# A change to a kernel

A Trainium2 kernel in Tile for eight cores. Each change is traced through the code before it is run; then its result is given, and at the end why.

## The inputs

From the reference program:

~~~python
D_MODEL = 1024
BATCH = 1
SEQ = 512
DEPTH = 2
LRU_WIDTH = D_MODEL
LRU_BLOCKS = 8
LRU_BLOCK = LRU_WIDTH // LRU_BLOCKS
CONV_WIDTH = 4
LRU_C = 8.0
FOX_HEADS = 16
FOX_HEAD_DIM = D_MODEL // FOX_HEADS
FOX_WIDTH = FOX_HEADS * FOX_HEAD_DIM
FOX_BLOCK = 128
MLSTM_HEADS = 8
MLSTM_HEAD_DIM = D_MODEL // MLSTM_HEADS
MLSTM_WIDTH = MLSTM_HEADS * MLSTM_HEAD_DIM
MLSTM_CHUNK = 64
N_BRANCHES = 3
PEER_HEADS = 8
PEER_TOPK = 16
N_KEYS = 128
N_EXPERTS = N_KEYS * N_KEYS
PEER_QDIM = 256
PEER_HALF = PEER_QDIM // 2
PEER_BLOCK = 64
NORM_EPS = 1e-6
IN_SIZES = (LRU_WIDTH, 3 * FOX_WIDTH, FOX_HEADS, 3 * MLSTM_WIDTH, 2 * MLSTM_HEADS, MLSTM_WIDTH, N_BRANCHES * D_MODEL)
IN_COLS = LRU_WIDTH + 3 * FOX_WIDTH + FOX_HEADS + 3 * MLSTM_WIDTH + 2 * MLSTM_HEADS + MLSTM_WIDTH + N_BRANCHES * D_MODEL
kernel_name = 'hybrid_rglru_fox_mlstm_peer'
~~~

The reference program's inputs, by name, type and shape, before any split over the cores:

~~~text
x: bfloat16 [1, 512, 1024]
norm1_w: bfloat16 [2, 1024]
w_in: bfloat16 [2, 1024, 11296]
lru_conv_w: bfloat16 [2, 4, 1024]
lru_conv_b: bfloat16 [2, 1024]
lru_wa: bfloat16 [2, 8, 128, 128]
lru_ba: bfloat16 [2, 1024]
lru_wx: bfloat16 [2, 8, 128, 128]
lru_bx: bfloat16 [2, 1024]
lru_lambda: bfloat16 [2, 1024]
fox_fgate_b: bfloat16 [2, 16]
mlstm_igate_b: bfloat16 [2, 8]
mlstm_fgate_b: bfloat16 [2, 8]
mlstm_norm_w: bfloat16 [2, 1024]
merge_gate_b: bfloat16 [2, 3072]
w_br_lru: bfloat16 [2, 1024, 1024]
w_br_fox: bfloat16 [2, 1024, 1024]
w_br_mlstm: bfloat16 [2, 1024, 1024]
w_out: bfloat16 [2, 1024, 1024]
norm2_w: bfloat16 [2, 1024]
peer_wq: bfloat16 [2, 1024, 2048]
peer_subkeys1: bfloat16 [2, 128, 128]
peer_subkeys2: bfloat16 [2, 128, 128]
peer_u: bfloat16 [2, 16384, 1024]
peer_v: bfloat16 [2, 16384, 1024]
final_norm_w: bfloat16 [1024]
~~~

## The kernel

This version passes the check below. Parts that the changes do not touch are left out, as marked.

~~~python
from contextlib import ExitStack
import concourse.bass as bass
from concourse import mybir
from concourse.kernels.custom_comms.mesh import tile_mesh_allgather_device, tile_mesh_alltoall_device
BF = mybir.dt.bfloat16
F16 = mybir.dt.float16
F32 = mybir.dt.float32
U32 = mybir.dt.uint32
ALU = mybir.AluOpType
AF = mybir.ActivationFunctionType
AX = mybir.AxisListType
G8 = [list(range(8))]
EPS = 1e-6
NEG = -3.0e38
C3 = ("core_a", "core_b", "hbm")
def input_shard_spec():
    return {
        "lru_conv_w": (None, None, C3),
        "lru_conv_b": (None, C3),
        "lru_wa": (None, C3, None, None),
        "lru_ba": (None, C3),
        "lru_wx": (None, C3, None, None),
# ... lines 23 to 31 left out
def kernel(tc, ins, outs):
    nc = tc.nc
    V, A, PE, GP, SP = nc.vector, nc.scalar, nc.tensor, nc.gpsimd, nc.sync
    pid = SP.partition_id()
    pidv = V.partition_id()
    NLE, EXPT, GELU = "natural_log_exp_and_others", "exp_and_others", "gelu_apprx_tanh_and_others"
    HF = [slice(0, 32), slice(32, 64)]
    with (
# ... lines 40 to 43 left out
        tc.tile_pool(name="dr", bufs=1, space=bass.MemoryType.DRAM) as dp,
        tc.manual_schedule(engines={mybir.EngineType.PE, mybir.EngineType.Activation, mybir.EngineType.SP}),
    ):
        def mm_ps(name, dt=F32):
            return pp.tile([128, 512 if dt == F32 else 1024], dt, name=name, tag="mm")
        def sm_ps(name, dt=F32):
            return pp.tile([128, 512 if dt == F32 else 1024], dt, name=name, tag="sm")
        BUFS = {"E1": 3, "P": 2, "PT": 2, "Et": 2}
        def tl(name, shape, dt, tag):
            return ap_.tile(list(shape), dt, name=name, tag=tag, bufs=BUFS.get(tag, 1))
        def big(name, shape=(128, 8, 1024), dt=BF):
            return wp.tile(list(shape), dt, name=name, tag="big", bufs=5)
        def after(dma, inst):
            tc.add_manual_dep(dma.ins, inst.ins.name,
                              mybir.DependencyInfo(mybir.DependencyClass.Sync, mybir.DependencyReason.SCHED_ONLY),
                              reason="order")
        def preload(s):
            A.preload_act_table_set(s)
# ... lines 62 to 70 left out
        rows = cp.tile([128, 128], BF, name="rows")
# ... lines 72 to 74 left out
        SEG = dict(lru=0, fq=1024, fk=2048, fv=3072, mq=4112, mk=5136, mv=6160, mo=7200,
                   g0=8224, g1=9248, g2=10272)
        WO = {s: i * 128 for i, s in enumerate(("lru", "fq", "fk", "mq", "mk", "mo", "g0", "g1", "g2", "fv", "mv", "g"))}
        def load_win(l):
            wt = wp.tile([128, 8 * 1568], BF, name=f"win{l}", tag="win")
# ... lines 80 to 85 left out
            wgl = cp.tile([128, 8, 32], BF, name=f"wgl{l}", tag="wgl")
            def ld(s, m):
                d = SP.dma_start(out=v[s], in_=wl[:, :, bass.ds(SEG[s] + pid * 128, 128)])
                if m is not None:
                    after(d, m)
            def first(m=None):
                for o, c in ((0, 4096), (16, 7184)):
                    d = SP.dma_start(out=wgl[:, :, o:o + 16], in_=wl[:, :, c:c + 16])
                    if m is not None:
                        after(d, m)
                ld("lru", m)
                ld("fq", m)
                for a, nme in enumerate(("lru_wa", "lru_wx")):
                    SP.dma_start(out=wax[:, a, :], in_=ins[nme][l, 0])
                if l:
                    for s in ("fk", "fv", "mv"):
                        ld(s, m)
            V.memset(v["g"], 0.0)
            def gate_cols():
                wg = v["g"]
                for c, off in ((0, bass.ds(2 * pidv, 1)), (32, bass.ds(1 + 2 * pidv, 1)),
                               (64, bass.ds(24 + pidv, 1)), (96, bass.ds(16 + pidv, 1))):
                    V.tensor_copy(wg[:, :, c:c + 3], wgl[:, :, off].broadcast_to([128, 8, 3]))
            def rest(m=None, j=0):
                for s in (("mq", "mk", "mo"), ("g0", "g1", "g2"))[j] if l else ("fk", "mq", "mk", "fv", "mv", "mo", "g0", "g1", "g2"):
                    ld(s, m)
# ... lines 112 to 124 left out
        gbb = cp.tile([128, 2], BF, name="gbb")
# ... lines 126 to 129 left out
        identh = cp.tile([128, 128], F16, name="identh")
        identb = cp.tile([128, 128], BF, name="identb")
# ... lines 132 to 135 left out
        onesb = cp.tile([128, 128], BF, name="onesb")
        V.memset(onesb[:], 1.0)
        maskb = cp.tile([128, 128], F16, name="maskb")
# ... lines 139 to 141 left out
        mask01 = cp.tile([128, 128], F16, name="mask01")
# ... lines 143 to 145 left out
        iota = cp.tile([128, 128], F16, name="iota")
# ... lines 147 to 152 left out
        self_ = cp.tile([128, 3, 128], BF, name="selrows")
# ... lines 154 to 158 left out
        selcol = cp.tile([128, 2], BF, name="selcol")
# ... lines 160 to 163 left out
        one11 = cp.tile([128, 1], F32, name="one11")
        V.memset(one11[:], 1.0)
        epsc = cp.tile([128, 1], F32, name="epsc")
        V.memset(epsc[:], EPS)
        oms = cp.tile([128, 128], BF, name="oms")
        V.memset(oms[:], 1.0 / 1024)
        identf = cp.tile([128, 128], F32, name="identf")
        V.tensor_copy(identf[:], identh[:])
        tiny = cp.tile([128, 1], F32, name="tiny")
        V.memset(tiny[:], 1e-37)
        mk = cp.tile([128, 4], F32, name="mk")
# ... lines 175 to 177 left out
        diag = cp.tile([128, 128], BF, name="diag")
        ones256 = onesb[:, 0:1].broadcast_to([128, 256])
        PTV = (0, 2, 3)
        def bass_pair(t, base):
            return [t[:, base:base + 128], t[:, base + 256:base + 384]]
        ssq = cp.tile([128, 12], F32, name="ssq")
        junk = tl("junk", [128, 2, 1024], BF, "D4")
        def stat(i):
            if i % 2 == 0:
                A.activation(junk[:, 0, :], x_sb[:, i, :], AF.Square, accum_out=ssq[:, i:i + 1])
            else:
                V.tensor_tensor_reduce(junk[:, 1, :], x_sb[:, i, :], x_sb[:, i, :], 1.0, 0.0, ALU.mult, ALU.add,
                                       ssq[:, i:i + 1])
        def scale(i):
            A.activation(ssq[:, 4 + i:5 + i], ssq[:, i:i + 1], AF.Ln, bias=epsc[:], scale=1.0 / 1024)
            A.activation(ssq[:, 8 + i:9 + i], ssq[:, 4 + i:5 + i], AF.Exp, scale=-0.5)
            V.tensor_scalar(xs[:, i, :], x_sb[:, i, :], ssq[:, 8 + i:9 + i], None, ALU.mult)
# ... lines 195 to 197 left out
        with tc.manual_schedule(engines={mybir.EngineType.DVE}):
# ... lines 199 to 207 left out
            cols = cp.tile([128, 128], F32, name="cols")
# ... lines 209 to 225 left out
            gb = cp.tile([128, 2], F32, name="gb")
            A.copy(gb[:], gbb[:])
            half = cp.tile([128, 16], F32, name="half")
# ... lines 229 to 235 left out
            lamt = cp.tile([128, 12], F32, name="lamt")
# ... lines 237 to 242 left out
            kk = cp.tile([128, 4], F32, name="kk")
            V.tensor_scalar(kk[:, 0:2], lamt[:, 8:10], 4.0, None, ALU.mult)
            V.tensor_scalar(kk[:, 2:4], lamt[:, 8:10], -4.0, None, ALU.mult)
            tsel = cp.tile([128, 16], F32, name="tsel")
            V.tensor_reduce(tsel[:], sel[:, :, :, 0], axis=AX.X, op=ALU.add)
            tselh = cp.tile([128, 16], F16, name="tselh")
            V.tensor_copy(tselh[:], tsel[:])
            hmask = cp.tile([128, 8], F32, name="hmask")
            V.tensor_reduce(hmask[:], sel[:, :, :, 0].rearrange("p t h -> p h t"), axis=AX.X, op=ALU.add)
        taps = cp.tile([128, 2, 4, 128], F16, name="taps")
# ... lines 253 to 255 left out
        xT = cp.tile([128, 8, 64], F32, name="xT")
        def own_x():
            xop = sm_ps("xop", BF)
            for k in range(8):
                PE.transpose(xop[:, k * 64:(k + 1) * 64], xo[:, k * 128:(k + 1) * 128], identb[0:64, 0:64])
            V.tensor_copy(xT[:].rearrange("p k t -> p (k t)"), xop[:, 0:512])
        class Rms:
            def __init__(self, wcol, out, sl=slice(0, 64)):
                self.wcol, self.out, self.sl, self.n = wcol, out, sl, sl.stop - sl.start
            def pre(self, ks=slice(0, 8)):
                n, sl = self.n, self.sl
                if ks.start == 0:
                    self.sq = tl("sq", [128, 8, 64], BF, "mhh")
                    self.xw = tl("xw", [128, 8, 64], F32, "mh")
                A.activation(self.sq[:, ks, 0:n], xT[:, ks, sl], AF.Square)
                V.tensor_tensor(self.xw[:, ks, 0:n], xT[:, ks, sl],
                                self.wcol[:, ks].unsqueeze(2).broadcast_to([128, ks.stop - ks.start, n]), ALU.mult)
            def mm(self):
                n = self.n
                ps = sm_ps("rms")
                for k in range(8):
                    PE.matmul(ps[:, 0:n], lhsT=oms[:], rhs=self.sq[:, k, 0:n], start=(k == 0), stop=(k == 7))
                rs = tl("rs", [128, 2, 64], F32, "rs")
                A.activation(rs[:, 0, 0:n], ps[:, 0:n], AF.Ln, bias=epsc[:])
                A.activation(rs[:, 1, 0:n], rs[:, 0, 0:n], AF.Exp, scale=-0.5)
                V.tensor_tensor(self.out, self.xw[:, :, 0:n], rs[:, 1:2, 0:n].broadcast_to([128, 8, n]), ALU.mult)
        UT = wp.tile([128, 16, 8, 128], BF, name="UT")
        def load_u(l, i):
            return SP.dma_start(out=UT[:, i].rearrange("p k e -> p (k e)"),
                                in_=ins["peer_u"][l][i * 128:(i + 1) * 128, :])
        class Ustream:
            def __init__(self, end, od):
                self.i, self.end, self.od = 0, end, od
            def go(self, n, eng=None):
                m = None
                for _ in range(n):
                    if self.i >= self.end:
                        return m
                    i = self.od[self.i]
                    utp = mm_ps("utp", BF)
                    for k in range(8):
                        m = PE.transpose(utp[:, k * 128:(k + 1) * 128], UT[:, i, k, :], identb[:])
                    on_v = i % 2 == 0 if eng is None else eng == "v"
                    (V.tensor_copy if on_v else A.copy)(UT[:, i].rearrange("p k e -> p (k e)"), utp[:])
                    self.i += 1
                return m
        def parts(t):
            return [t[:, o:o + 1536].rearrange("p (r s t) -> p r s t", r=8, s=3) for o in (0, 1536)]
        def a2a(o, i):
            tile_mesh_alltoall_device(tc, o.rearrange("p r s t -> p r (s t)"), i.rearrange("p r s t -> p r (s t)"),
                                      replica_groups=G8)
        class Mixer:
# ... lines 308 to 339 left out
            def proj(self, seg, h):
                ps = mm_ps("proj")
                for k in range(8):
                    m = PE.matmul(ps[:, 0:256], lhsT=self.w[seg][:, k, :], rhs=self.xnT[:, k, 256 * h:256 * h + 256],
                                  start=(k == 0), stop=(k == 7))
                self.last = m
                return ps[:, 0:256]
            def hs(self, h):
                return slice(256 * h, 256 * h + 256)
            def p_lru(self, h):
                A.copy(self.zp[:, 3 + 256 * h:259 + 256 * h], self.proj("lru", h))
            def p_g(self, h):
                A.activation(self.gz[:, self.hs(h)], self.proj("g", h), AF.Identity, bias=gb[:, self.l:self.l + 1])
            def p_fq(self, h):
                A.activation(self.fqT[:, self.hs(h)], self.proj("fq", h), AF.Copy, scale=0.125)
            def p_fk(self, h):
                V.tensor_copy(self.fkT[:, self.hs(h)], self.proj("fk", h))
            def p_mq(self, h):
                A.activation(self.mqT[:, self.hs(h)], self.proj("mq", h), AF.Copy, scale=128.0 ** -0.5)
            def p_mk(self, h):
                V.tensor_copy(self.mkT[:, self.hs(h)], self.proj("mk", h))
            def p_v(self, i):
                vps = mm_ps("vps")
                for k in range(8):
                    self.vm = PE.matmul(vps[:, 0:256], lhsT=self.xnT[:, k, i * 128:(i + 1) * 128], rhs=self.w["v"][:, k, :],
                              start=(k == 0), stop=(k == 7))
                V.tensor_copy(self.vx[:, i, 0:256], vps[:, 0:256])
            def slot(self, s, h):
                return (self.sA if s < 3 else self.sB)[:, :, s % 3, HF[h]]
            def tok(self, apx):
                return apx.rearrange("p (r j) -> p r j", r=8)
            def p_gate(self, b, h):
                A.activation(self.slot((1, 2, 5)[b], h), self.tok(self.proj(f"g{b}", h)), AF.Identity, bias=hgb(self.l, b), scale=0.5)
            def p_og(self, h):
                og = self.og[:, self.hs(h)]
                A.activation(og, self.proj("mo", h), AF.Tanh, scale=0.5)
                V.tensor_scalar(og, og, 1.0, hnw(self.l), ALU.add, ALU.mult)
            def g_chain(self, h):
                g, hs = self.grow, self.hs(h)
                gz = self.gz[:, hs]
                t = self.og[:, hs]
                A.activation(t, gz, AF.Abs)
                A.activation(t, t, AF.Exp, scale=-1.0)
                A.activation(t, t, AF.Ln, bias=one11[:])
                V.scalar_tensor_tensor(t, gz, 0.0, t, ALU.min, ALU.subtract)
                V.tensor_tensor_scan(g[:, 3, hs], ones256, t, 0.0 if h == 0 else g[:, 3, 255:256], ALU.mult, ALU.add)
            def g_fix(self, h):
                hs = self.hs(h)
                V.tensor_copy(self.grow[96:99, 3, hs], self.gz[96:99, hs])
                f, t = self.grow[:, 3, hs], self.og[:, hs]
                hm = self.lrx[:, hs].bitcast(BF)
                V.tensor_copy(hm[:, 0:256], f)
                V.scalar_tensor_tensor(t, hm[:, 0:256], mk[:, 2:3], f, ALU.mult, ALU.add)
                V.tensor_copy(hm[:, 256:512], t)
                V.scalar_tensor_tensor(self.cmb[:, hs], hm[:, 256:512], mk[:, 3:4], t, ALU.mult, ALU.add)
            def conv(self, h):
                cv = self.cv[h] = mm_ps("cv")
                for k in range(4):
                    PE.matmul(cv[:, 0:256], lhsT=taps[:, self.l, k, :], rhs=self.zp[:, k + 256 * h:k + 256 * h + 256],
                              start=(k == 0), stop=(k == 3))
            def lru_gates(self, h):
                hs = self.hs(h)
                A.activation(self.xch[:, hs], self.cv[h][:, 0:256], AF.Identity, bias=cvec(0, self.l))
                rp = self.rp[h] = mm_ps("rp")
                PE.matmul(rp[:, 0:256], lhsT=self.w["wa"], rhs=self.xch[:, hs], start=True, stop=True)
                PE.matmul(rp[:, 256:512], lhsT=self.w["wx"], rhs=self.xch[:, hs], start=True, stop=True)
            def lru_act(self, h):
                l, hs, lr, rp = self.l, self.hs(h), self.lr, self.rp[h]
                t3, l0, l1, l2 = self.lrx[:, hs], lr[:, 0, hs], lr[:, 1, hs], lr[:, 2, hs]
                A.activation(l0, rp[:, 0:256], AF.Tanh, bias=hba(l), scale=0.5)
                A.activation(l1, rp[:, 256:512], AF.Tanh, bias=hbx(l), scale=0.5)
                A.activation(l2, l0, AF.Exp, bias=kk[:, 2 + l:3 + l], scale=kk[:, 2 + l:3 + l])
                A.activation(l0, l0, AF.Tanh, bias=kk[:, l:l + 1], scale=kk[:, l:l + 1])
                V.tensor_tensor(t3, l2, l2, ALU.mult)
                V.scalar_tensor_tensor(t3, t3, 1.0, l0, ALU.add, ALU.mult)
                V.scalar_tensor_tensor(l1, l1, 1.0, self.xch[:, hs], ALU.add, ALU.mult)
            def lru_end(self, h):
                hs, lr, t3 = self.hs(h), self.lr, self.lrx[:, self.hs(h)]
                A.activation(t3, t3, AF.Ln, bias=tiny[:])
                A.activation(t3, t3, AF.Exp, scale=0.5)
                V.scalar_tensor_tensor(lr[:, 1, hs], lr[:, 1, hs], 0.5, t3, ALU.mult, ALU.mult)
                V.tensor_tensor_scan(lr[:, 0, hs], lr[:, 2, hs], lr[:, 1, hs], 0.0 if h == 0 else lr[:, 0, 255:256],
                                     ALU.mult, ALU.add)
            def lru_out(self, h):
                A.copy(self.slot(0, h), self.tok(self.lr[:, 0, self.hs(h)]))
            def m_eps(self, h):
                hs = self.hs(h)
                eps_ = sm_ps("eps_")
                PE.matmul(eps_[:, 0:256], lhsT=self_[:, 2, :], rhs=self.cmb[:, hs], start=True, stop=True)
                V.tensor_tensor_scan(self.Mb[:, hs], ones256, eps_[:, 0:256], 0.0 if h == 0 else self.Mb[:, 255:256],
                                     ALU.mult, ALU.max)
            def m_col(self, h):
                colp = sm_ps("colp")
                for jj in range(2):
                    j = 2 * h + jj
                    PE.matmul(colp[:, 4 * jj:4 * jj + 2], lhsT=self.cmb[:, j * 128:(j + 1) * 128], rhs=selcol[:],
                              start=True, stop=True)
                c = self.col[:, 2 * h:2 * h + 2, :]
                V.tensor_copy(c[:, :, 0:2], colp[:, 0:8].rearrange("p (j x) -> p j x", j=2)[:, :, 0:2])
                for jj in range(2):
                    V.tensor_tensor_reduce(diag[:], self.Mb[:, (2 * h + jj) * 128:(2 * h + jj + 1) * 128], identf[:], 1.0, 0.0,
                                           ALU.mult, ALU.add, c[:, jj, 2:3])
                V.tensor_tensor(c[:, :, 3], c[:, :, 1], c[:, :, 2], ALU.add)
                A.activation(c[:, :, 4], c[:, :, 3], AF.Exp, scale=-1.0)
            EB = {0: [(0, [(0, 0, 0), (1, 1, 256)], 384)],
                  1: [(384, [(0, 2, 0), (1, 2, 256)], 512), (896, [(2, 2, 0), (3, 3, 256)], 384)]}
            def epos(self, j, i):
                for base, blks, _ in self.EB[i // 2]:
                    for jj, q0, o in blks:
                        if jj == j:
                            return base + o + (i - q0) * 128
            def m_sp(self, h):
                for gi, (base, blks, n) in enumerate(self.EB[h]):
                    sp = self.sp[gi] = sm_ps("sp")
                    for j, q0, o in blks:
                        w = (2 * h + 2 - q0) * 128
                        PE.matmul(sp[:, o:o + w], lhsT=self.mkT[:, j * 128:(j + 1) * 128],
                                  rhs=self.mqT[:, q0 * 128:q0 * 128 + w], start=True, stop=True)
            def m_E(self, h):
                for gi, (base, blks, n) in enumerate(self.EB[h]):
                    Et = tl("Et", [128, 512], F32, "Et")
                    for j, q0, o in blks:
                        w = (2 * h + 2 - q0) * 128
                        A.activation(Et[:, o:o + w], self.Mb[:, q0 * 128:q0 * 128 + w], AF.Exp,
                                     bias=self.col[:, j, 0:1], scale=-1.0)
                    E = self.Em[:, base:base + n]
                    V.scalar_tensor_tensor(E, Et[:, 0:n], 1.0, self.sp[gi][:, 0:n], ALU.min, ALU.mult)
                    if h == 0 or gi == 1:
                        d = bass_pair(self.Em, base)
                        for x in d:
                            V.tensor_tensor(x, x, mask01[:], ALU.mult)
            def m_nps(self, h):
                if self.mh is None:
                    self.mh = tl("mh", [128, 4, 128], F32, "mh")
                mst, mh = self.mst, self.mh
                nps = sm_ps("nps")
                for ii in range(2):
                    i = 2 * h + ii
                    for j in range(i + 1):
                        e = self.epos(j, i)
                        PE.matmul(nps[:, 129 * ii:129 * ii + 129], lhsT=self.Em[:, e:e + 128], rhs=self.vx[:, j, 128:257],
                                  start=(j == 0), stop=(j == i))
                n3 = nps[:, 0:258].rearrange("p (i c) -> p i c", i=2)
                m2 = mst[:, 2 * h:2 * h + 2, :]
                V.scalar_tensor_tensor(m2[:, :, 1], n3[:, :, 128], -1.0, self.col[:, 2 * h:2 * h + 2, 4], ALU.mult, ALU.max)
                V.tensor_tensor(m2[:, :, 0], n3[:, :, 128], m2[:, :, 1], ALU.max)
                V.reciprocal(m2[:, :, 1], m2[:, :, 0])
                V.tensor_tensor(mh[:, 2 * h:2 * h + 2, :], n3[:, :, 0:128], m2[:, :, 1:2].broadcast_to([128, 2, 128]), ALU.mult)
                for i in (2 * h, 2 * h + 1):
                    V.bn_stats(mst[:, i, 2:8], mh[:, i, :])
                    V.bn_aggr(mst[:, i, 8:10], mst[:, i, 2:8])
            def m_ln(self, h):
                mst, mh, mr = self.mst, self.mh, self.mr
                A.activation(mr[:, 2 * h:2 * h + 2], mst[:, 2 * h:2 * h + 2, 9], AF.Ln, bias=epsc[:])
                A.activation(mr[:, 4 + 2 * h:6 + 2 * h], mr[:, 2 * h:2 * h + 2], AF.Exp, scale=-0.5)
                if self.mhh is None:
                    self.mhh = tl("mhh", [128, 4, 128], F16, "mhh")
                for i in (2 * h, 2 * h + 1):
                    V.tensor_scalar(self.mhh[:, i, :], mh[:, i, :], mst[:, i, 8:9], mr[:, 4 + i:5 + i],
                                    ALU.subtract, ALU.mult)
            def m_out(self, h):
                mtp = sm_ps("mtp", F16)
                for i in range(2):
                    PE.transpose(mtp[:, i * 128:(i + 1) * 128], self.mhh[:, 2 * h + i, :], identh[:])
                V.tensor_tensor(self.slot(4, h), self.tok(mtp[:, 0:256]), self.tok(self.og[:, self.hs(h)]), ALU.mult)
            def f_negc(self, h):
                hs = self.hs(h)
                ncp = sm_ps("ncp")
                for x in range(2):
                    PE.matmul(ncp[:, 256 * x:256 * x + 256], lhsT=self_[:, x, :], rhs=self.cmb[:, hs], start=True, stop=True)
                A.copy(self.negc[:, :, hs], ncp[:].rearrange("p (x t) -> p x t", x=2))
            def f_S(self, qt):
                n = (qt + 1) * 128
                fst = self.fst[:, qt]
                for x in range(2):
                    S = mm_ps("S")
                    hp = slice(64 * x, 64 * x + 64)
                    PE.matmul(S[:, 0:n], lhsT=self.fqT[hp, qt * 128:n], rhs=self.fkT[hp, 0:n], start=True, stop=False)
                    PE.matmul(S[:, n - 128:n], lhsT=identh[:], rhs=maskb[:], start=False, stop=True)
                    V.tensor_tensor_reduce(self.ss[:, x, 0:n], S[:, 0:n], self.negc[:, x, 0:n], 1.0, NEG, ALU.add, ALU.max,
                                           fst[:, 0, x:x + 1])
                V.tensor_scalar(fst[:, 1, :], fst[:, 0, :], -1.0, None, ALU.mult)
            def f_E(self, qt):
                n = (qt + 1) * 128
                fst = self.fst[:, qt]
                P = self.P[qt] = tl("P", [128, 2, 512], F16, "P")
                for x in range(2):
                    A.activation(P[:, x, 0:n], self.ss[:, x, 0:n], AF.Exp, bias=fst[:, 1, x:x + 1],
                                 accum_out=fst[:, 2, x:x + 1])
                V.reciprocal(fst[:, 0, :], fst[:, 2, :])
            def f_T(self, qt):
                n = (qt + 1) * 128
                ptp = sm_ps("ptp", F16)
                for x in range(2):
                    for j in range(qt + 1):
                        PE.transpose(ptp[:, x * n + j * 128:x * n + (j + 1) * 128], self.P[qt][:, x, j * 128:(j + 1) * 128],
                                     identh[:])
                PT = self.PT[qt] = tl("PT", [128, 1024], F16, "PT")
                (V.tensor_copy if qt in PTV else A.copy)(PT[:, 0:2 * n], ptp[:, 0:2 * n])
            def f_O(self, qt):
                n = (qt + 1) * 128
                op = sm_ps("op")
                for x in range(2):
                    for j in range(qt + 1):
                        PE.matmul(op[:, 64 * x:64 * x + 64], lhsT=self.PT[qt][:, x * n + j * 128:x * n + (j + 1) * 128],
                                  rhs=self.vx[:, j, 64 * x:64 * x + 64], start=(j == 0), stop=(j == qt))
                V.tensor_tensor(self.yb[:, qt, :].rearrange("p (x d) -> p x d", x=2),
                                op[:, 0:128].rearrange("p (x d) -> p x d", x=2),
                                self.fst[:, qt, 0, :].unsqueeze(2).broadcast_to([128, 2, 64]), ALU.mult)
            def f_Y(self, qt):
                ytp = sm_ps("ytp", F16)
                PE.transpose(ytp[:, 0:128], self.yb[:, qt, :], identh[:])
                r0 = 4 * (qt % 2)
                V.tensor_copy(self.sB[:, r0:r0 + 4, 0, HF[qt // 2]], ytp[:, 0:128].rearrange("p (r j) -> p r j", r=4))
            def send_first(self):
                l = self.l
                self.rA = tl(f"rcva{l}", [128, 8, 3, 64], F16, "rcva")[:]
                a2a(self.rA, self.sA)
                self.wq0 = wp.tile([128, 8, 1024], BF, name=f"wq0_{l}", tag="win")
            def whole(self, us):
                with tc.manual_schedule(engines={mybir.EngineType.DVE}):
                    seq(self, us, """lru0 g0 gch0 lru1 g1 fix0 gch1 fq0 fk0 ox mq0 mk0 conv0 eps0 v0 lrug0 negc0 conv1 fix1 v1
                        lrug1""")
                seq(self, us, """EXPT lact0 og0 S0 col0 sp0 E0 lact1 eps1 negc1 S1 mE0 fq1 T0 og1 E1 NLE lend0 fk1 mq1 nps0 O0 T1
                    lend1 mk1 Y0 col1 O1 ln0 v2 S2 sp1 Y1 v3 E2 mout0 lout0 S3 mE1 gate00 gate01 T2 E3 lout1
                    gate10 nps1 gate11 sendA T3 O2 O3 Y2 gate20 ldU Y3 ln1 gate21 mout1""")
            def part1(self, us, hook1, hook2):
                seq(self, us, "g0 lru0 fq0")
                hook1()
                seq(self, us, "gch0 fix0 conv0 fk0 v0")
                hook2()
                seq(self, us, "v1")
                self.dep = self.vm
                seq(self, us, """lrug0 mq0 mk0 gate00 eps0 negc0 EXPT lact0 og0 S0 col0 sp0 E0 S1 mE0 gate10 T0
                    E1 gate20 nps0""")
            def part2(self, us):
                seq(self, us, """g1 lru1 NLE gch1 fix1 O0 T1 fq1 conv1 fk1 lend0 Y0 mq1 O1 mk1 lrug1 v2 v3 eps1 negc1 ln0 Y1
                    EXPT lact1 og1 NLE lend1 mout0 lout0 S2 col1 sp1 uv uv E2 S3 lout1 mE1 gate01 T2 E3 gate11 ua nps1
                    sendA T3 ua O2 O3 Y2 gate21 Y3 ln1 ua ua mout1""")
        def seq(m, us, text):
            names = dict(g=m.p_g, lru=m.p_lru, fq=m.p_fq, fk=m.p_fk, mq=m.p_mq, mk=m.p_mk, v=m.p_v, og=m.p_og,
                         gch=m.g_chain, fix=m.g_fix, conv=m.conv, lrug=m.lru_gates, lact=m.lru_act, lend=m.lru_end,
                         lout=m.lru_out, eps=m.m_eps, col=m.m_col, sp=m.m_sp, mE=m.m_E, nps=m.m_nps, ln=m.m_ln,
                         mout=m.m_out, negc=m.f_negc, S=m.f_S, E=m.f_E, T=m.f_T, O=m.f_O, Y=m.f_Y)
            for t in text.split():
                if t in ("EXPT", "NLE"):
                    preload(EXPT if t == "EXPT" else NLE)
                elif t == "ox":
                    own_x()
                elif t == "sendA":
                    m.send_first()
                elif t == "u":
                    us.go(1)
                elif t in ("ua", "uv"):
                    us.go(1, t[1])
                elif t == "ldU":
                    us.end = 4
                    for i in range(2, 4):
                        after(load_u(0, i), m.last)
                elif t.startswith("gate"):
                    m.p_gate(int(t[4]), int(t[5]))
                else:
                    names[t[:-1]](int(t[-1]))
        class Vphase:
            def __init__(self, l, act, wrc, vt):
                self.l, self.act, self.wrc, self.vt = l, act, wrc, vt
            def coef(self, hh, groups=(0, 1, 2, 3)):
                for i4 in groups:
                    s4 = slice(4 * i4, 4 * i4 + 4)
                    wv_ = self.wrc[hh][:, :, s4, :].rearrange("p r i t -> p i r t")
                    V.tensor_tensor(wv_, self.act[:].rearrange("p i (r t) -> p i r t", r=8)[:, s4, :, HF[hh]],
                                    wv_, ALU.mult)
            def k(self, hh, k, t0=0, n=32):
                if k == 0:
                    self.n = n
                    self.ysn = tl("ysn", [128, 2048], F16, "D4")[:, 0:64 * n].rearrange("p (r k t) -> p r k t", r=8, k=8)
                vp = mm_ps("vp")
                for i in range(16):
                    m = PE.matmul(vp[:, 0:8 * n], lhsT=self.vt[i // 8][:, i % 8, k * 128:(k + 1) * 128],
                                  rhs=self.wrc[hh][:, :, i, t0:t0 + n], start=(i == 0), stop=(i == 15))
                (V.tensor_copy if k % 2 == 0 else A.copy)(
                    self.ysn[:, :, k, :], vp[:, 0:8 * n].rearrange("p (r t) -> p r t", r=8))
                return m
            def send(self):
                n = self.n
                self.yrc = tl("yrc", [128, 2048], F16, "C4")[:, 0:64 * n].rearrange("p (r k t) -> p r k t", r=8, k=8)
                tile_mesh_alltoall_device(tc, self.yrc.rearrange("p r k t -> p r (k t)"),
                                          self.ysn.rearrange("p r k t -> p r (k t)"), replica_groups=G8)
            def red(self, hh):
                yp = sm_ps("yp")
                for r in range(8):
                    PE.matmul(yp[:, 0:256], lhsT=identh[:], rhs=self.yrc[:, r].rearrange("p k t -> p (k t)"),
                              start=(r == 0), stop=(r == 7))
                V.tensor_tensor(xT[:, :, HF[hh]], xT[:, :, HF[hh]],
                                yp[:, 0:256].rearrange("p (k t) -> p k t", k=8), ALU.add)
        def final_part(q, yrc, j0, n, last):
            rs = slice(j0, j0 + n)
            y = [sm_ps("yp")[:, 0:4 * n] for _ in range(2)]
            for h in range(2):
                if last:
                    PE.matmul(y[h], lhsT=identf[:], rhs=xT[:, 4 * h:4 * h + 4, rs], start=True, stop=False)
            if last:
                wps = mm_ps("warm")
                for _ in range(26):
                    PE.matmul(wps[:, 0:128], lhsT=identh[:], rhs=identh[:], start=True, stop=True)
            for h in range(2):
                for r in range(8):
                    PE.matmul(y[h], lhsT=identh[:], rhs=yrc[:, r, 4 * h:4 * h + 4].rearrange("p k t -> p (k t)"),
                              start=(r == 0 and not last), stop=(r == 7))
            yield
            sq = tl("sq", [128, 8, 64], BF, "mhh")
            xw = tl("xw", [128, 8, 64], F16, "mh")
            for h in range(2):
                y3 = y[h].rearrange("p (k t) -> p k t", k=4)
                ks = slice(4 * h, 4 * h + 4)
                if not last:
                    V.tensor_tensor(xT[:, ks, rs], xT[:, ks, rs], y3, ALU.add)
                    y3 = xT[:, ks, rs]
                A.activation(sq[:, ks, 0:n], y3, AF.Square)
                V.tensor_tensor(xw[:, ks, 0:n], y3, nf[:, ks].unsqueeze(2).broadcast_to([128, 4, n]), ALU.mult)
            yield
            ps = sm_ps("rms")
            for k in range(8):
                PE.matmul(ps[0:n, 0:1], lhsT=sq[:, k, 0:n], rhs=oms[:, 0:1], start=(k == 0), stop=(k == 7))
            fp = [(sm_ps, mm_ps)[h]("fp", F16) for h in range(2)]
            for k in range(8):
                PE.transpose(fp[k // 4][0:n, (k % 4) * 128:(k % 4 + 1) * 128], xw[:, k, 0:n], identh[:])
            rc = tl("rs", [128, 2, 64], F32, "rs")
            A.activation(rc[0:n, 0, 0:1], ps[0:n, 0:1], AF.Ln, bias=epsc[0:n])
            A.activation(rc[0:n, 1, 0:1], rc[0:n, 0, 0:1], AF.Exp, scale=-0.5)
            ob = tl("ob", [32, 1024], BF, "Et")
            V.tensor_scalar(ob[0:n, 0:512], fp[0][0:n, 0:512], rc[0:n, 1, 0:1], None, ALU.mult)
            A.activation(ob[0:n, 512:1024], fp[1][0:n, 0:512], AF.Copy, scale=rc[0:n, 1, 0:1])
            og_ = big(f"og{q}", (n, 8, 1024))
            tile_mesh_allgather_device(tc, og_[:], ob[0:n, :], "R p f -> S p R f", replica_groups=G8)
            t0 = 256 * (j0 // 32)
            SP.dma_start(out=outs[0][0, t0:t0 + 256, :].rearrange("(r t) d -> t r d", r=8)[j0 % 32:j0 % 32 + n],
                         in_=og_[:])
            yield
        def load_wq(l, hf, t, q):
            return SP.dma_start(out=t[:, 2 * q:2 * q + 2, :],
                                in_=ins["peer_wq"][l].rearrange("(k p) c -> p k c", p=128)[
                                    :, 2 * q:2 * q + 2, hf * 1024:(hf + 1) * 1024])
        def load_merge(l, dep):
            wbr = []
            for nme in ("w_br_lru", "w_br_fox", "w_br_mlstm", "w_out"):
                t = big(f"{nme}_{l}")
                for q in range(4):
                    d = SP.dma_start(out=t[:, 2 * q:2 * q + 2, :],
                                     in_=ins[nme][l].rearrange("(k p) c -> p k c", p=128)[:, 2 * q:2 * q + 2, :])
                    if dep is not None:
                        after(d, dep)
                wbr.append(t)
            return wbr[:3], wbr[3]
        def load_sub(l):
            t = tl("subn", [128, 2, 128], BF, "subn")
            SP.dma_start(out=t[:, 0, :], in_=ins["peer_subkeys1"][l])
            SP.dma_start(out=t[:, 1, :], in_=ins["peer_subkeys2"][l])
            return t
        mix = Mixer(0, w_cur, xnT)
        us_next = Ustream(2, list(range(16)))
        for l in range(2):
            w = w_cur
            us = us_next
            if l == 0:
                wbr, wo = load_merge(0, None)
                subn = load_sub(0)
                for i in range(2):
                    load_u(0, i)
                mix.whole(us)
            else:
                subn = load_sub(1)
                for i in (12, 13, 14, 15, 0, 1, 2, 3, 4, 5, 6, 7):
                    after(load_u(1, i), mix.dep)
                wbr, wo = load_merge(1, mix.dep)
                mix.part2(us)
            rcvt = tl(f"rcvt{l}", [128, 4096], F16, "xnT")
            mix.rB = rcvt[:, 0:1536].rearrange("p (r s t) -> p r s t", r=8, s=3)
            a2a(mix.rB, mix.sB)
            rcvb = big(f"rcv{l}", (128, 4096), F32)
            subT = tl("subT", [128, 2, 128], BF, "subT")
            sbp = sm_ps("sbp", BF)
            for j in range(2):
                PE.transpose(sbp[:, j * 128:(j + 1) * 128], subn[:, j, :], identb[:])
            V.tensor_copy(subT[:].rearrange("p j n -> p (j n)"), sbp[:, 0:256])
            wq = [mix.wq0, big(f"wq1_{l}")]
            us.go(1, "v")
            preload(EXPT)
            A.activation(mix.rA[:, :, 1:3, :], mix.rA[:, :, 1:3, :], AF.Tanh)
            A.activation(mix.rB[:, :, 2, :], mix.rB[:, :, 2, :], AF.Tanh)
            preload(NLE)
            mT = tl("mT", [128, 8, 64], F16, "mT")
            macc = rcvb[:, 0:1536].rearrange("p (b j t) -> p b j t", b=3, j=8)
            for b in range(3):
                if b == 1:
                    us.go(2, "v")
                mps = [mm_ps("mp")]
                mps.append(mm_ps("mp") if b == 2 else mps[0])
                for j in range(8):
                    for k in range(8):
                        mp = mps[j // 4]
                        m = PE.matmul(mp[:, j * 64:(j + 1) * 64], lhsT=wbr[b][:, k, j * 128:(j + 1) * 128],
                                      rhs=mix.rA[:, k, 0, :] if b == 0 else mix.rB[:, k, b - 1, :], start=(k == 0), stop=(k == 7))
                        if b == 0 and (j, k) == ((7, 7) if l == 0 else (5, 0)):
                            for hf, q in ((0, 0), (0, 1), (0, 2), (0, 3), (1, 0), (1, 1), (1, 2), (1, 3)):
                                after(load_wq(l, hf, wq[hf], q), m)
                        if k == 7 and j % 4 == 3 and b == 2:
                            js = slice(j - 3, j + 1)
                            V.scalar_tensor_tensor(macc[:, b, js], mix.rB[:, js, 2, :], 1.0,
                                                   mp[:, (j - 3) * 64:(j + 1) * 64].rearrange("p (j t) -> p j t", j=4),
                                                   ALU.add, ALU.mult)
                            V.tensor_tensor(mT[:, js], macc[:, 0, js], macc[:, 2, js], ALU.add)
                if b < 2:
                    V.scalar_tensor_tensor(macc[:, b], mix.rA[:, :, 1 + b, :], 1.0, mp[:].rearrange("p (j t) -> p j t", j=8),
                                           ALU.add, ALU.mult)
                if b == 1:
                    V.tensor_tensor(macc[:, 0], macc[:, 0], macc[:, 1], ALU.add)
            us.go(1 if l == 0 else 2)
            hown = tl("hown", [128, 8, 64], F16, "hown")
            r2 = Rms(n2(l), hown[:])
            xps = [mm_ps("xp"), mm_ps("xp")]
            for jh in range(2):
                xp = xps[jh]
                ks = slice(4 * jh, 4 * jh + 4)
                for j in range(4):
                    for k in range(8):
                        PE.matmul(xp[:, j * 64:(j + 1) * 64], lhsT=wo[:, k, (4 * jh + j) * 128:(4 * jh + j + 1) * 128],
                                  rhs=mT[:, k, :], start=(k == 0), stop=(k == 7))
                xk = xT[:, ks].rearrange("p k t -> p (k t)")
                V.scalar_tensor_tensor(xk, xp[:, 0:256], 0.5, xk, ALU.mult, ALU.add)
                r2.pre(ks)
            us.go(1)
            r2.mm()
            us.go(16)
            hnT = tl(f"hnT{l}", [128, 8, 512], F16, "xnT")
            tile_mesh_allgather_device(tc, hnT[:].rearrange("p k (r t) -> p k r t", r=8), hown[:],
                                       "R p k t -> S p k R t", replica_groups=G8)
            qT = tl("qT", [128, 2, 4, 16, 8], F16, "zp")
            qps = [sm_ps("qp"), sm_ps("qp")]
            for hw in range(2):
                for hf in range(2):
                    for h in range(4 * hw, 4 * hw + 4):
                        c = (h % 4) * 256 + hf * 128
                        for k in range(8):
                            m_q = PE.matmul(qps[hf][:, h * 64:(h + 1) * 64], lhsT=wq[hw][:, k, c:c + 128],
                                      rhs=hown[:, k, :], start=(k == 0), stop=(k == 7))
            vsrc = ins["peer_v"][l].rearrange("(i p) d -> p i d", p=128)
            act = big(f"act{l}", (128, 16, 512), F16)
            wrb = big(f"wr{l}", (128, 2, 8, 16, 32), F16)
            vt = [big(f"v{j}_{l}") for j in range(2)]
            wsnb = big(f"wsn{l}", (128, 2, 8, 16, 8, 4), F16)
            def load_v(j, m):
                for q in range(4):
                    after(SP.dma_start(out=vt[j][:, 2 * q:2 * q + 2, :],
                                       in_=vsrc[:, 8 * j + 2 * q:8 * j + 2 * q + 2, :]), m)
            if l == 0:
                for ii in range(4, 12):
                    after(load_u(0, ii), m_q)
            sps = [sm_ps("s1p"), sm_ps("s2p")]
            for hf in range(2):
                (V.tensor_copy if hf == 0 else A.copy)(
                    qT[:, hf], qps[hf][:].rearrange("p (h t T) -> p T t h", h=8, T=4))
            for hf in range(2):
                for T in range(4):
                    PE.matmul(sps[hf][:, T * 128:(T + 1) * 128], lhsT=qT[:, hf, T].rearrange("p t h -> p (t h)"),
                              rhs=subT[:, hf, :], start=True, stop=True)
            v1 = tl("v1", [128, 4, 16], F32, "v1")
            v2 = tl("v2", [128, 4, 16], F32, "v2")
            i1 = tl("i1", [128, 4, 16], U32, "i1")
            sT = [[sps[j][:, T * 128:(T + 1) * 128] for T in range(4)] for j in range(2)]
            for T in range(4):
                V.max(v2[:, T, 0:8], sT[1][T])
            sc = tl("sc", [128, 4, 128], F32, "Et")
            V.tensor_tensor(sc[:], sps[1][:].rearrange("p (T n) -> p T n", T=4),
                            v2[:, :, 0:1].broadcast_to([128, 4, 128]), ALU.subtract)
            for T in range(4):
                s1, s2 = sT[0][T], sT[1][T]
                tr1 = tl("tr1", [128, 128], F32, "mkT")
                tr2 = tl("tr2", [128, 128], F32, "fqT")
                V.max(v1[:, T, 0:8], s1)
                V.match_replace(tr1[:], v1[:, T, 0:8], s1, NEG)
                V.max(v1[:, T, 8:16], tr1[:])
                V.max_index(i1[:, T, 0:8], v1[:, T, 0:8], s1)
                V.max_index(i1[:, T, 8:16], v1[:, T, 8:16], tr1[:])
                V.match_replace(tr2[:], v2[:, T, 0:8], s2, NEG)
                V.max(v2[:, T, 8:16], tr2[:])
            cand = tl("cand", [128, 4, 100], F32, "vx")
            V.tensor_tensor(cand[:, :, 0:64].rearrange("p T (a b) -> p T a b", a=4),
                            v1[:, :, 0:4].unsqueeze(3).broadcast_to([128, 4, 4, 16]),
                            v2[:].unsqueeze(2).broadcast_to([128, 4, 4, 16]), ALU.add)
            V.tensor_tensor(cand[:, :, 64:100].rearrange("p T (a b) -> p T a b", a=12),
                            v1[:, :, 4:16].unsqueeze(3).broadcast_to([128, 4, 12, 3]),
                            v2[:, :, 0:3].unsqueeze(2).broadcast_to([128, 4, 12, 3]), ALU.add)
            ct = tl("ct", [128, 4, 16], F32, "ct")
            for T in range(4):
                cr = tl("cr", [128, 100], F32, "mqT")
                V.max(ct[:, T, 0:8], cand[:, T, :])
                V.match_replace(cr[:], ct[:, T, 0:8], cand[:, T, :], NEG)
                V.max(ct[:, T, 8:16], cr[:])
            b16 = lambda a: a.broadcast_to([128, 4, 16])
            sm = tl("sm", [128, 8, 4, 16], F32, "mh")
            z = tl("z", [128, 8, 4], F32, "z")
            V.tensor_tensor(sm[:, 0], ct[:], b16(ct[:, :, 0:1]), ALU.subtract)
            V.tensor_tensor(sm[:, 2], v1[:], b16(v1[:, :, 0:1]), ALU.subtract)
            V.scalar_tensor_tensor(z[:, 2, :], v1[:, :, 0], -1.0, v1[:, :, 0], ALU.mult, ALU.max)
            V.scalar_tensor_tensor(z[:, 3, :], v2[:, :, 0], -1.0, v2[:, :, 0], ALU.mult, ALU.max)
            V.tensor_tensor(z[:, 2, :], z[:, 2, :], z[:, 3, :], ALU.add)
            V.tensor_tensor(z[:, 2, :], z[:, 2, :], sm[:, 0, :, 15], ALU.subtract)
            V.tensor_tensor(z[:, 4, :], ct[:, :, 15], v2[:, :, 0], ALU.subtract)
            V.scalar_tensor_tensor(z[:, 5, :], z[:, 2, :], -(2.0 ** -19), z[:, 4, :], ALU.mult, ALU.add)
            V.tensor_tensor(sm[:, 5], b16(z[:, 5, :].unsqueeze(2)), v1[:], ALU.subtract)
            V.tensor_scalar(sm[:, 5], sm[:, 5], 1.0, None, ALU.min)
            scf = sc[:].rearrange("p T n -> p (T n)")
            A.activation(scf, scf, AF.Exp)
            erd = dp.tile([128, 512], F32, name=f"erd{l}")
            SP.dma_start(out=erd[:], in_=scf)
            erdv = erd[:].rearrange("(t h) n -> h t n", h=8)
            o8 = us.od[0]
            erb = [wrb[:].rearrange("p a r i t -> p (a r i t)").bitcast(F32).rearrange("p (s n) -> p s n", n=512),
                   UT[:, o8:o8 + 8].rearrange("p s k e -> p s (k e)").bitcast(F32)]
            def er_load(j):
                for x in range(16):
                    SP.dma_start(out=erb[j][8 * x:8 * x + 8], in_=erdv[:, 8 * j:8 * j + 8])
            er_load(0)
            up_, un = [None], [0]
            def u_run(n):
                for _ in range(n):
                    q, k = un[0] // 8, un[0] % 8
                    un[0] += 1
                    i = us.od[q]
                    if k == 0:
                        if us.i <= q + 1:
                            us.end = 16
                            us.go(q + 2 - us.i, 'a' if q < 8 else None)
                        up_[0] = mm_ps("up")
                    up = up_[0]
                    m = PE.matmul(up[:], lhsT=UT[:, i, k, :], rhs=hnT[:, k, :], start=(k == 0), stop=(k == 7))
                    if k == 7:
                        if q == 0:
                            if l == 0:
                                for ii in range(12, 16):
                                    after(load_u(0, ii), m)
                            load_v(0, m)
                        A.activation(act[:, i, :], up[:], AF.Gelu_apprx_tanh)
                return m
            preload(GELU)
            u_run(40)
            if us.i < 7:
                us.end = 16
                us.go(1, "a")
            preload(NLE)
            A.activation(sm[:, 6], sm[:, 5], AF.Exp)
            A.activation(sm[:, 1], sm[:, 0], AF.Exp)
            A.activation(sm[:, 3], sm[:, 2], AF.Exp)
            preload(GELU)
            V.tensor_reduce(z[:, 0, :], sm[:, 1], axis=AX.X, op=ALU.add)
            V.reciprocal(z[:, 1, :], z[:, 0, :])
            V.tensor_tensor(sm[:, 4], sm[:, 3], b16(z[:, 1, :].unsqueeze(2)), ALU.mult)
            V.tensor_copy(sm[:, 7], i1[:])
            zz = tl("zz", [128, 4096], mybir.dt.uint8, "C4")
            zq = zz[:, 0:2048].bitcast(F32).rearrange("p (T n) -> p T n", T=4)
            zh = zz[:, 2048:4096].bitcast(F16).rearrange("p (j T n) -> p j T n", j=2, T=4)
            hm = hmask[:].unsqueeze(1).unsqueeze(2).broadcast_to([128, 4, 16, 8])
            for o, j in ((zq, 6), (zh[:, 0], 4), (zh[:, 1], 7)):
                V.tensor_tensor(o.rearrange("p T (k h) -> p T k h", h=8),
                                sm[:, j].unsqueeze(3).broadcast_to([128, 4, 16, 8]), hm, ALU.mult)
            u_run(18)
            rows3 = sm_ps("rows3")
            for T in range(4):
                PE.matmul(rows3[:, T * 16:T * 16 + 16], lhsT=zq[:, T, :], rhs=tsel[:], start=True, stop=True)
                for j in range(2):
                    PE.matmul(rows3[:, 64 + j * 64 + T * 16:64 + j * 64 + T * 16 + 16], lhsT=zh[:, j, T, :],
                              rhs=tselh[:], start=True, stop=True)
            rw = tl("rw", [128, 3, 4, 16], F32, "rw")
            V.tensor_copy(rw[:].rearrange("p j T t -> p (j T t)"), rows3[:, 0:192])
            m_u = u_run(6)
            er_load(1)
            pair = [None]
            def p_mm(t):
                if t % 2 == 0:
                    pair[0] = tl("Pm", [128, 2, 4, 128], F16, "P"), tl("Am", [128, 2, 4, 128], F16, "PT")
                Pm, Am = pair[0][0][:, t % 2], pair[0][1][:, t % 2]
                er = erb[t // 8][:, t % 8]
                for T in range(4):
                    e = er[:, T * 128:(T + 1) * 128]
                    V.scalar_tensor_tensor(Pm[:, T, :], e, rw[:, 0, T, t:t + 1], e, ALU.is_ge, ALU.mult)
                    (V if T < 2 else GP).tensor_scalar(Am[:, T, :], iota[:], rw[:, 2, T, t:t + 1], rw[:, 1, T, t:t + 1],
                                                       ALU.is_equal, ALU.mult)
                return Pm, Am
            wrc = [wrb[:, 0], wrb[:, 1]]
            wsn = [wsnb[:, 0], wsnb[:, 1]]
            def w_mm(t, pa):
                hh, tt = t // 8, t % 8
                wps = mm_ps("wps")
                for T in range(4):
                    m = PE.matmul(wps[:, T * 128:(T + 1) * 128], lhsT=pa[0][:, T, :], rhs=pa[1][:, T, :], start=True, stop=True)
                A.copy(wsn[hh][:, :, :, tt, :].rearrange("p c i T -> p (c i) T"),
                       wps[:].rearrange("p (T ci) -> p ci T", T=4))
                if tt == 7:
                    tile_mesh_alltoall_device(tc, wrc[hh].rearrange("p r i t -> p r (i t)"),
                                              wsn[hh].rearrange("p c i t T -> p c (i t T)"), replica_groups=G8)
                return m
            vph = Vphase(l, act, wrc, vt)
            vk = 0
            load_v(1, m_u)
            if l == 0:
                w_cur, win_first, win_gate, win_rest = load_win(1)
            with tc.manual_schedule(engines={mybir.EngineType.DVE}):
                pa = p_mm(0)
                for t in range(16):
                    nxt = p_mm(t + 1) if t < 15 and t != 11 else None
                    if t < 12:
                        m = u_run(6 if t % 3 == 0 else 5)
                        if l == 0 and t == 9:
                            win_first(m)
                        if l == 0 and t == 11:
                            win_rest(m)
                    else:
                        vph.k(0, vk)
                        vk += 1
                    if t == 11:
                        vph.coef(0, [us.od[4 * g] // 4 for g in range(4)])
                        nxt = p_mm(12)
                    m_w = w_mm(t, pa)
                    pa = nxt
                if l == 0:
                    for i in range(8, 12):
                        after(load_u(1, i), m_w)
                while vk < 8:
                    m = vph.k(0, vk)
                    vk += 1
                vph.send()
                yA = vph.yrc
                vph.coef(1)
                nb = 32 if l == 0 else 16
                for k in range(3 if l == 0 else 4):
                    m = vph.k(1, k, 0, nb)
# ... lines 977 to 1013 left out
                def ag(h):
                    tile_mesh_allgather_device(
                        tc, xnT[:, :, 256 * h:256 * h + 256].rearrange("p k (r t) -> p k r t", r=8), xown[:, :, HF[h]],
                        "R p k t -> S p k R t", replica_groups=G8)
# ... lines 1018 to 1023 left out
                def redb():
                    vph.red(1)
                    rr[1].pre()
                def rmsb():
                    rr[1].mm()
                    ag(1)
                mix.part1(us_next, redb, rmsb)
~~~

## The check

Each version is built for the chip and then run in the instruction-level simulator with its race detector on. The run must end, and the outputs must be finite and agree with the reference within bounds. A version can fail by a data race, a semaphore race, a deadlock, NaN or inf, wrong values, a read of memory that it has not written, or a refusal by the build. The simulator fills memory that was never written with NaN and refuses most reads of bytes that still belong to an earlier tile. Tile gives a tile its slot at its first write; tiles of one tag take their slots in the order in which the code first writes them, while other ready work may be reordered; a deadlock over slots is found when the kernel is built.

## Change 1, to the kernel above

~~~diff
--- before.py
+++ after.py
@@ -593,7 +593,7 @@
                 elif t in ("ua", "uv"):
                     us.go(1, t[1])
                 elif t == "ldU":
-                    us.end = 4
+                    us.end = 5
                     for i in range(2, 4):
                         after(load_u(0, i), m.last)
                 elif t.startswith("gate"):
@@ -793,7 +793,7 @@
                     after(SP.dma_start(out=vt[j][:, 2 * q:2 * q + 2, :],
                                        in_=vsrc[:, 8 * j + 2 * q:8 * j + 2 * q + 2, :]), m)
             if l == 0:
-                for ii in range(4, 12):
+                for ii in range(5, 12):
                     after(load_u(0, ii), m_q)
             sps = [sm_ps("s1p"), sm_ps("s2p")]
             for hf in range(2):
~~~

### Trace

1. Hunks.
 - Hunk 1, in `seq`, token `ldU`: `us.end = 4` becomes `us.end = 5`. It touches the `Ustream` bound for layer 0, so how many UT blocks may be transposed early. The loop `for i in range(2, 4)` under it stays as it was.
 - Hunk 2, in the layer-0 branch after the qT matmuls: `range(4, 12)` becomes `range(5, 12)`. It removes one DMA, `load_u(0, 4)`, which writes `UT[:, 4]` (128 partitions x 1024 bf16). No pool tag, shape or semaphore is altered by hand.

2. Who loads UT in layer 0? `load_u(l, i)` writes `UT[:, i]` from `ins["peer_u"][l]`, one block per call. The printed layer-0 calls are: `for i in range(2): load_u(0, i)` gives 0, 1; `ldU` gives 2, 3; hunk 2's loop gives 5, 6, 7, 8, 9, 10, 11; `for ii in range(12, 16)` inside `u_run` at q == 0 gives 12 to 15. In the version before, the third set was 4 to 11, so the four sets covered 0..15 exactly once. Now block 4 is in no set.

3. Did the edit mean to move the load of block 4 into `ldU`? That would need `range(2, 5)`. The diff shows `for i in range(2, 4):` as unchanged context, so the trips are i = 2 and i = 3 only. The bound moved to 5; the load did not come with it.

4. Where is block 4 first read? `us_next = Ustream(2, list(range(16)))`, so od[j] = j and `self.i` starts at 0. `mix.whole(us)` contains `ldU` but no `u`, `ua` or `uv`, so i stays 0 with end = 5. The calls after it run so:
 - `us.go(1, "v")` after subT: block 0, i = 1.
 - `us.go(2, "v")` at b == 1: blocks 1 and 2, i = 3.
 - `us.go(1 if l == 0 else 2)`: one trip, block 3, i = 4.
 - `us.go(1)` before `r2.mm()`: the test `self.i >= self.end` is 4 >= 5, false, so block 4 is transposed. With end = 4 this call returned at once.
 - `us.go(16)`: i = 5, returns.
 So eight `PE.transpose(utp[...], UT[:, 4, k, :], identb[:])` now issue, k = 0..7.

5. Could anything else have written `UT[:, 4]` by then? The other printed writers are the copy-back inside `go`, which for block 4 follows the transposes; `er_load(1)`, which writes `erb[1]` over `UT[:, o8:o8 + 8]` with o8 = 0 but only after `u_run(40)`, `u_run(18)` and `u_run(6)`; and layer 1's `load_u(1, ...)`, later still. Even the old load of block 4 sat after the `m_q` matmuls, textually below this `us.go(1)`. UT has a single `wp.tile` call with no earlier tile shown under its name, so the bytes under block 4 hold no data. Lines 195-197 and 308-339 are left out, but the four sets in step 2 made up a complete layer-0 load without them, so nothing printed suggests another load there.

6. Does Tile catch or order this? Its semaphores come from the recorded accesses. The tile has a slot from `load_u(0, 0)`, so the read of an unwritten block has no writer to wait for and simply proceeds. No wait is created, so no cycle arises from it either.

7. What follows the read? Block 4 is even and eng is None, so `V.tensor_copy` writes the transposed garbage back to `UT[:, 4]`. At q = 4 `u_run` uses it as lhsT of `up`, then `act[:, 4, :]` gets the Gelu of it. NaN would therefore spread into vp and the outputs, but only downstream of the read itself.

8. Remaining places: does block 5 stay sound? `u_run` at q = 0 calls `us.go(q + 2 - us.i, ...)`, with us.i = 5 the test `us.i <= 1` is false. At q = 4 it is 5 <= 5, so `go(1, 'a')` transposes block 5, whose load follows `m_q` earlier in the code and is tracked as a write. The extra `utp` takes one more turn of tag "mm"; it is written by PE and freed by its one copy, with no later holder. Harmless.

9. Weighing: the extra transpose turn is benign, while the missing `load_u(0, 4)` is certain on every schedule. The first event is PE reading `UT[:, 4]`, which nothing wrote; NaN in later values would be its consequence. The forecast is a failure as a read of unwritten memory.

Verdict before the run: it reads memory that it has not written, or goes out of bounds (chance of passing: 2 in 100).

### Result

The version produced NaN or inf.

~~~text
concourse.bass_interp.WorkerFailure: Worker process crashed during simulation: 1 (exit code 1), 2 (exit code 1), 3 (exit code 1), 4 (exit code 1), 5 (exit code 1), 6 (exit code 1), 7 (exit code 1), 8 (exit code 1)
Worker 1 raised bass_rust.NonfiniteError: utp_1320 has 131072 nan elements, 100%
(The other workers' errors are in this exception's `raised`, and on stderr.)
~~~

## Trying a fix

Steps 3 to 5 found this fault: no call loads block 4, yet `us.go(1)` before `r2.mm()` transposes it. In the message, `utp_1320` is the `utp` tile of `us.go`, and its 131072 NaN elements are 128 x 1024, all 100% of that block's transposes.

~~~diff
--- before.py
+++ after.py
@@ -595,5 +595,5 @@
                 elif t == "ldU":
                     us.end = 5
-                    for i in range(2, 4):
+                    for i in range(2, 5):
                         after(load_u(0, i), m.last)
                 elif t.startswith("gate"):
~~~

With `range(2, 5)` the token `ldU` loads blocks 2, 3 and 4, so the layer-0 sets cover 0 to 15 once each, and block 4 is written before the transposes in `us.go(1)` read it. The bound 5 stays. New risks are one more load beside the first exchange and one earlier turn of tag "mm", whose `utp` is freed by a single copy. Both look harmless; a second fault hidden behind the NaN remains possible but unlikely. Chance of passing: 93 in 100.

The patched version passed the check.

The pass confirms that the missing load of block 4 was the fault; the patched version was not run on a chip. The patch cures it: the load is real, and its write comes before the transposes in the code. It gives up nothing of the change and keeps both hunks. The load could also stand beside `load_u(0, i)` in `for i in range(2)`, ahead of `mix.whole(us)`.

## Why change 1 failed

The rule comes from the code, with the check's statement that unwritten memory is NaN: each `UT` block must be loaded before `Ustream.go` transposes it. Before the change, `us.end = 4` held block 4 back until `u_run` raised the bound to 16, and by then `range(4, 12)` had loaded it.

On a chip the failing version would be harmed too (not run): layer 0 would use leftover SBUF bytes as block 4 of `peer_u`, so `act[:, 4, :]` would be wrong, though not necessarily NaN.

The trace in hindsight. Step 4 decided it, together with the load sets of steps 2 and 3; both counts hold.

Step 8 is false in "The extra `utp` takes one more turn", repeated in step 9 as "the extra transpose turn". Layer 0 has 16 block transposes either way; block 4's moved from `u_run` at q == 3, where `us.i <= 4` held, to the earlier `us.go(1)`.

Step 5 leaned on left-out lines being free of a load; the NaN, and the pass once `ldU` loads block 4, settle that doubt. The read itself was not refused: the NaN was reported in `utp`, the output of the transposes. Step 9 and the verdict therefore found the right read but named the wrong kind of failure, since step 9 had set NaN down as a mere consequence. The patched version passed, so the check found no second fault behind the first.

To carry over. When a change raises the bound of a consuming loop or trims a load loop, list the blocks of every load loop and check that each block is loaded before its first read; here `range(5, 12)` dropped block 4 and the untouched `range(2, 4)` did not take it up.
